# A change to a kernel

A Trainium2 kernel in raw Bass. Each change is traced through the code before it is run; then its result is given, and at the end why.

## The inputs

From the reference program:

~~~python
D_MODEL = 1024
BATCH = 1
SEQ = 512
DEPTH = 2
CONF_WIDTH = 512
CONF_KERNEL = 31
SC_WIDTH = 512
SC_KERNEL = 3
MLA_HEADS = 8
QK_NOPE = 64
QK_ROPE = 32
V_HEAD = 64
Q_LORA = 384
KV_LORA = 256
MLA_WIDTH = MLA_HEADS * V_HEAD
ROPE_THETA = 10000.0
Q_BLOCK = 128
N_BRANCH = 3
LN_EPS = 1e-5
RMS_EPS = 1e-6
DEEPNORM_ALPHA = (2 * DEPTH) ** 0.25
DEEPNORM_BETA = (8 * DEPTH) ** -0.25
ADA_SCALE = 0.5
IN_SIZES = (2 * CONF_WIDTH, CONF_WIDTH, 3 * SC_WIDTH, SC_WIDTH, Q_LORA, KV_LORA, QK_ROPE, MLA_WIDTH, N_BRANCH * D_MODEL)
D_IN = 2 * CONF_WIDTH + CONF_WIDTH + 3 * SC_WIDTH + SC_WIDTH + Q_LORA + KV_LORA + QK_ROPE + MLA_WIDTH + N_BRANCH * D_MODEL
CTX_LEN = 256
GRID_W = 64
N_MIXERS = 2
EXPAND = 2
D_INNER = EXPAND * D_MODEL
MLSTM_HEADS = 4
MLSTM_HEAD_DIM = D_INNER // MLSTM_HEADS
CHUNK = 64
CONV_K = 3
FOURIER_GROUPS = 8
FOURIER_GROUP_DIM = D_INNER // FOURIER_GROUPS
N_MLSTM_LAYERS = (DEPTH + 1) // 2
N_FOURIER_LAYERS = DEPTH // 2
EPS = 1e-6
H = MLSTM_HEADS
def setup_inputs(seed=0):
    out = dict(first_inputs(seed))
    for name, value in second_inputs(seed + 1).items():
        if name != "x":
            out[name + "_2"] = value
    return out
def setup_inputs(seed=0):
    import zlib
    import numpy as np
    out = dict(_drawn_inputs(seed))
    spreads = {}
    factors = {'b_ada': 8.0,
     'conv_a_w': 2.808,
     'conv_a_b': 8.0,
     'ln_a_g': 8.0,
     'ln_a_b': 8.0,
     'q_norm_g': 8.0,
     'kv_norm_g': 8.0,
     'w_uq': 8.0,
     'w_ukv': 4.372,
     'w_c_out': 4.558,
     'm_conv_b_2': 3.446,
     'm_b_i_2': 8.0}
    for name, (base, spread) in spreads.items():
        noise = np.random.default_rng([zlib.crc32(name.encode()), seed]).standard_normal(out[name].shape)
        drawn = base * np.exp(spread * noise) if base else spread * noise
        out[name] = __import__('jax').numpy.asarray(drawn.astype(out[name].dtype))
    for name, factor in factors.items():
        out[name] = (out[name] * factor).astype(out[name].dtype)
    return out
~~~

## The kernel

This version passes the check below. Parts that the changes do not touch are left out, as marked.

~~~python
from contextlib import ExitStack
import numpy as np
import concourse.bass as bass
from concourse import mybir
F32 = mybir.dt.float32
F32R = mybir.dt.float32r
I32 = mybir.dt.int32
ACT = mybir.ActivationFunctionType
ALU = mybir.AluOpType
AX = mybir.AxisListType.X
D = 1024
KT = D // 128
S = 512
# ... lines 14 to 31 left out
FG = 8
FD = E2 // FG
# ... lines 34 to 41 left out
ADA_PARTS = 3 * D // S
# ... lines 43 to 66 left out
NVEC = _at
class Count:
# ... lines 69 to 76 left out
    def also(self, *label):
        assert label not in self.at, label
        self.at[label] = self.n
    def when(self, *label):
        return self.known[label] if self.known is not None else 1
def program(nc, io, known):
    ctx = ExitStack()
    with ctx:
        base = (nc.sbuf_base + 63) // 64 * 64
        names = [0]
        def at(offset, shape, dtype=F32):
            names[0] += 1
            return nc.alloc_sbuf_tensor_at(f"t{names[0]}_{offset}", list(shape), dtype, offset=base + offset)
        def sem(name):
            return ctx.enter_context(nc.semaphore(name))
        KB = 1024
        R_H, R_U, R_W = 0, 16 * KB, 48 * KB
        R_ADA, R_L, R_B = 84 * KB, 92 * KB, 122 * KB
        R_T, R_Q, R_V, R_C = 138 * KB, 148 * KB, 180 * KB, 196 * KB
        T = 2 * KB
# ... lines 97 to 124 left out
        ident, mask, ones = (at(R_C + T + 512 * i, [128, 128]) for i in range(3))
        vec = at(R_C + 2 * T, [128, NVEC])
# ... lines 127 to 131 left out
        ada = at(o_small + 384, [128, 5, 3 * KT])
# ... lines 133 to 142 left out
        banks = [ctx.enter_context(nc.psum_tensor(f"bank{i}", [128, 512], F32)) for i in range(8)]
        x_park = nc.dram_tensor("x_park", [KT, 128, S], F32, kind="Internal").ap()
        pe_done, act_done, dve_done = sem("pe_done"), sem("act_done"), sem("dve_done")
        weights_hi, weights_lo = sem("weights_hi"), sem("weights_lo")
# ... lines 147 to 150 left out
        c_landed, vec_landed, consts_landed, pos_landed = (sem(f"{n}_landed") for n in ("c", "vec", "consts", "pos"))
# ... lines 152 to 190 left out
        fyH, fyL = at(84 * KB, [128, 16, S], F32R), at(116 * KB, [128, 16, S], F32R)
# ... lines 192 to 196 left out
        f_yH, f_yL = at(F0 + 8 * KB, [128, 4, 256], F32R), at(F0 + 12 * KB, [128, 4, 256], F32R)
# ... lines 198 to 201 left out
        assert F0 + 24 * KB + 1056 <= R_C + T
        xm_park = nc.dram_tensor("xm_park", [MH, NC, 128, SEQ], F32, kind="Internal").ap()
        xc_park = nc.dram_tensor("xc_park", [MH, NC, 128, S], F32, kind="Internal").ap()
        s_park = nc.dram_tensor("s_park", [MH, 4, 128, SEQ], F32, kind="Internal").ap()
        ctx_landed, dft_landed, mask_landed = sem("ctx_landed"), sem("dft_landed"), sem("mask_landed")
        xm_parked, xc_parked = ([sem(f"{n}_parked{i}") for i in range(2)] for n in ("xm", "xc"))
        s_parked, xc_low = sem("s_parked"), sem("xc_low")
        xm_back, xc_back, s_back = sem("xm_back"), sem("xc_back"), sem("s_back")
        A_STORED = [("x", 0, 0), ("gates", 0), ("x", 0, 1), ("x", 0, 2), ("x", 0, 3)]
        for h in range(MH):
            A_STORED += [("x", h + 1, 0)] if h + 1 < MH else []
            A_STORED += [("q", h, 0), ("q", h, 1), ("k", h, 0), ("k", h, 1)]
            A_STORED += [("gates", h + 1)] + [("x", h + 1, c) for c in (1, 2, 3)] if h + 1 < MH else []
        A_ORDER = [("gates", 0), *(("x", 0, c) for c in range(NC))]
        for h in range(MH):
            more = h + 1 < MH
            queries, keys = [("q", h, 0), ("q", h, 1)], [("k", h, 0), ("k", h, 1)]
            ahead = [("x", h + 1, c) for c in ((1,) if h else (1, 2))] if more else []
            A_ORDER += [("x", h + 1, 0)] if more else []
            A_ORDER += ahead + queries + keys if h == 0 else queries + ahead + keys
            A_ORDER += ([("x", h + 1, 2), ("gates", h + 1), ("x", h + 1, 3)] if h else [("x", 1, 3), ("gates", 1)]) if more else []
        AB = {key: BASE_A + i for i, key in enumerate(A_ORDER)}
        A_SOURCE = [BASE_A + A_STORED.index(key) for key in A_ORDER]
        def B_Z(h): return BASE_B + PER_HEAD_B * h
        def B_W(h): return BASE_B + PER_HEAD_B * h + 8
        def B_FU(g): return BASE_F + (4 * g - 2 if g else 0)
        def B_FZ(g): return BASE_F + 4 * g + (4 if g + 1 < FG else 2)
        B_FO = BASE_F + 4 * FG
        F_BANK = (2, 3, 7)
        PAIR_A, PAIR_B, PAIR_C = (0, 2), (1, 3), (4, 5)
        QUERY_BANK = (PAIR_A, PAIR_B, PAIR_C, PAIR_A)
        KEY_BANK = (PAIR_B, PAIR_A)
        S_BANK = (PAIR_B, PAIR_A)
        def X_BANK(h, c): return (PAIR_A, PAIR_B, PAIR_C, PAIR_A)[c] if h == 0 else PAIR_B if (h, c) == (1, 1) else PAIR_C
        V_BANK = (6, 7, 2, 3, 6, 7)
        W_BANK = (0, 1, 6, 7)
        GQ, GK, GV = 0, NC, 2 * NC
        CONTEXT_PART = {5: range(4), 6: range(4, 6), 7: range(6, KT)}
        cp, ca, cd = (Count(known and known[i]) for i in range(3))
        p, a, d = cp.mark, ca.mark, cd.mark
        P, A, Dn = cp.when, ca.when, cd.when
        def V(name, l=0, j=0, n=1):
            return vec[:, VEC[name, l] + j:VEC[name, l] + j + n]
        block = ctx.enter_context(nc.Block())
        def B_QL(l): return PER_LAYER * l
        def B_KVL(l): return PER_LAYER * l + 3
        def B_KR(l): return PER_LAYER * l + 5
        def B_UQ(l): return PER_LAYER * l + 6
        def B_UKV(l): return PER_LAYER * l + 9
        def B_A(l): return PER_LAYER * l + 11
        def B_B(l): return PER_LAYER * l + 19
        def B_AG(l): return PER_LAYER * l + 35
        def B_CG(l): return PER_LAYER * l + 39
        def B_Y(l): return PER_LAYER * l + 43
        def B_O(l): return PER_LAYER * l + 79
        UNITS = [(i, h) for i in range(4) for h in range(HEADS)]
        def units_of(step): return 0 if step == 0 else 1 if step < 23 else 2 if step < 28 else 0
        ADA_PAIR = [[(1, 0, 1), (3, 1, 4)], [(2, 1, 2), (2, 2, 3)]]
        ADA_STEPS = sorted([*range(12), *range(0, 12, 3)])
        ADA_LATE, ADA_FEW, ADA_DENSE = 39, 12, 49
        ADA_AT = ADA_STEPS + [ADA_LATE + m * (ADA_DENSE - ADA_LATE) // ADA_FEW for m in range(ADA_FEW)]
        ADA_AT += [ADA_DENSE + m * 27 // (16 * (ADA_PARTS - 1) - ADA_FEW) for m in range(16 * (ADA_PARTS - 1) - ADA_FEW)]
        ADA_COLUMNS = {15: 0, **{ADA_AT[16 * g + 15] + 3: g for g in range(1, ADA_PARTS)}}
        def ada_block(l, g, n):
            return g * 16 + n if l == 0 else 96 + g * 8 + n // 2
        UKV_BLOCKS = [B_UKV(l) + k for l in range(L1) for k in range(2)]
        def by_head(raw): return raw[:].rearrange("p (h t c) -> p h t c", h=HEADS, t=2)
        @block.sync
        def _(sp):
            def first_ada(k):
                sp.dma_start(ada_first[k][:], io["w_ada"][2 * k:2 * k + 2].rearrange("t p c -> p t c")).then_inc(ada_first_landed[k], 16)
            sp.dma_start(c_in[:], io["c_cols"]).then_inc(c_landed, 16)
            first_ada(1)
            first_ada(3)
            for r in range(RING):
                sp.dma_start(w_raw[r][:], io["blocks"][r]).then_inc(raw_landed[r], 16)
            sp.dma_start(vec[:], io["vectors"]).then_inc(vec_landed, 16)
# ... lines 279 to 292 left out
            def load_block(b, slot):
                sp.wait_ge(weights_lo, b + 1)
# ... lines 295 to 312 left out
            for n, source in enumerate(A_SOURCE):
                b = BASE_A - RING + n
                sp.wait_ge(weights_lo, b + 1)
# ... lines 316 to 319 left out
        @block.gpsimd
        def _(pool):
            def low_part(b, slot):
# ... lines 323 to 326 left out
                low.then_inc(weights_lo, 1)
            def key_value_low(b):
# ... lines 329 to 334 left out
                low.then_inc(weights_lo, 1)
# ... lines 336 to 360 left out
        @block.scalar
        def _(act):
            split = [0]
            def split_to(n):
                while split[0] < min(n, NBLOCKS):
# ... lines 366 to 369 left out
                    elif b >= RING:
                        act.wait_ge(pe_done, P("block", b - RING))
# ... lines 372 to 399 left out
            def u_high(l, j):
                act.wait_ge(dve_done, Dn(l, "u", j))
                if l and j == 0:
                    act.wait_ge(pe_done, P("block", B_Y(l - 1) + 35))
# ... lines 404 to 415 left out
            def norm_std(cols, n, label, tmp=tmp, bank=3):
                act.wait_ge(pe_done, P(*label, "sq", n - 1))
                act.activation(tmp[2][:, 0:cols], banks[bank][:, 0:cols], ACT.Sqrt, bias=eps_rms[:], scale=1.0 / (128 * n))\
# ... lines 419 to 423 left out
            for l in range(L1):
# ... lines 425 to 435 left out
                def evac(dst, bank, label, step, func=ACT.Copy, **kw):
                    act.wait_ge(pe_done, P(*label))
                    act.activation(dst, bank, func, **kw).then_inc(act_done, a(*label))
# ... lines 439 to 636 left out
                for j in range(KT):
# ... lines 638 to 643 left out
                    if l < L1 - 1:
                        continue
# ... lines 646 to 653 left out
                    if j in (5, 6):
                        for i in CONTEXT_PART[j]:
                            norm_high(cH2, i, CTX, ada[:, 3, i:i + 1], ("nc",), ctx_tmp)
# ... lines 657 to 663 left out
                if l == L1 - 1:
                    for i in CONTEXT_PART[7]:
                        norm_high(cH2, i, CTX, ada[:, 3, i:i + 1], ("nc",), ctx_tmp)
# ... lines 667 to 674 left out
            norm_std(S, KT, ("n0",), bank=5)
            for j in range(KT // 2):
                layer_out(L1 - 1, j)
            for j in range(KT):
                norm_high(uH, j, S, ada[:, 2, j:j + 1], ("n0",))
# ... lines 680 to 745 left out
            for h in range(MH):
# ... lines 747 to 786 left out
                if h == MH - 1:
                    act.wait_ge(pe_done, P("gate_k", h, NC - 1))
                    for bank, lo, hi in ((banks[6], 0, CTX), (banks[7], CTX, SEQ)):
                        act.activation(g_in[0:8, lo:hi], bank[64:72, 0:hi - lo], ACT.Copy).then_inc(act_done, a())
                        act.activation(g_z[32:40, lo:hi], bank[96:104, 0:hi - lo], ACT.Copy).then_inc(act_done, a("g_low", lo))
                if more:
# ... lines 793 to 809 left out
                    continue
                for i in range(4):
                    score_out(h, i)
                    if i == 0:
# ... lines 814 to 816 left out
                        act.activation(g_e[0:8, :], g_e[0:8, :], ACT.Ln, bias=ones[0:8, 0:1]).then_inc(act_done, a("g_ln"))
# ... lines 818 to 821 left out
            for h in range(MH):
# ... lines 823 to 830 left out
                def weights_dir(i):
# ... lines 832 to 841 left out
                    ca.also("w_dir", h, i)
# ... lines 843 to 910 left out
            for j in range(KT):
                norm_high(uH, j, S, ada[:, 4, j:j + 1], ("n1",))
# ... lines 913 to 925 left out
            def fz_evac(g):
# ... lines 927 to 930 left out
                for c in range(2):
                    act.wait_ge(pe_done, P("fz", g, c))
                    if g:
                        act.wait_ge(dve_done, Dn("f_yL", g - 1, c))
                    act.activation(f_s[c][:], banks[c][:], ACT.Tanh, scale=0.5).then_inc(act_done, a("fz", g, c))
                    split_to(B_FZ(g) + c + 1 + RING)
            def fy_high(g):
                for c in range(2):
                    act.wait_ge(dve_done, Dn("fy", g, c))
                    act.activation(fyH[:, 2 * g + c, :], f_s[c][:], ACT.Copy, scale=0.5).then_inc(act_done, a("fyH", g, c))
            fu_evac(0)
            fy_evac(0)
            for g in range(FG):
                if g + 1 < FG:
                    fu_evac(g + 1)
                fz_evac(g)
                if g + 1 < FG:
                    fy_evac(g + 1)
                fy_high(g)
            for j in range(KT):
                act.wait_ge(pe_done, P("f_out", j))
# ... lines 952 to 959 left out
        @block.vector
        def _(dve):
# ... lines 962 to 973 left out
            dve.memset(ones[:], 1.0).then_inc(dve_done, d())
# ... lines 975 to 981 left out
            def first_ada_part(part, tiles=KT):
# ... lines 983 to 994 left out
                cd.also("ada_first", part)
            def ada_out(row, bias, first, n, at=0):
                dve.tensor_tensor(ada[:, row, first:first + n], banks[7][:, at + first:at + first + n],
                                  V("b_ada", bias, first, n), ALU.add).then_inc(dve_done, d())
            made = [0]
            def products(block):
                l, at = divmod(block, PER_LAYER)
                while made[0] < 16 * ADA_PARTS * (l + 1):
# ... lines 1003 to 1007 left out
                    _, col, _ = ADA_PAIR[l][which]
# ... lines 1009 to 1044 left out
            def first_half(half):
# ... lines 1046 to 1048 left out
                cd.also("first_out", half)
                wd()
                dve.tensor_scalar(scale1[:, 0, 4 * half:4 * half + 4], ada[:, 0, KT + 4 * half:KT + 4 * half + 4], 1.0, None, ALU.add)\
# ... lines 1052 to 1058 left out
            def norm_scales(row, g):
                wd()
                dve.tensor_scalar(scale1[:, 0, :], ada[:, row, KT:2 * KT], 1.0, None, ALU.add).then_inc(dve_done, d())
# ... lines 1062 to 1084 left out
            def context_parts(js):
                norm_parts(ctx_x, cH2, cL2, js, CTX, lambda i: ada[:, 3, i:i + 1], ("nc",), ctx_tmp)
            def gate_over_alpha(l):
                gate = ada[:, l, 2 * KT:3 * KT]
                wd()
                dve.tensor_scalar(gate, gate, 1.0 / ALPHA, None, ALU.mult).then_inc(dve_done, d())
            def input_scales(l):
                wd()
                dve.tensor_scalar(scale1[:, 1, :], ada[:, l, KT:2 * KT], 1.0, None, ALU.add).then_inc(dve_done, d())
# ... lines 1094 to 1098 left out
                dve.tensor_tensor(scale1[:, 1, :], scale1[:, 1, :], ada[:, l, 0:KT], ALU.add).then_inc(dve_done, d(l, "input_scales"))
# ... lines 1100 to 1104 left out
            def spread_gates(h):
                b = AB["gates", h]
                dve.wait_ge(weights_lo, b + 1)
# ... lines 1108 to 1115 left out
                cd.also("gate_w", h)
            for l in range(L1):
                for j in range(KT + 2 if l == 0 else 0):
# ... lines 1119 to 1125 left out
                    if j < KT:
                        if j >= 3:
                            wd(l, "uL", j - 3)
                        dve.tensor_scalar(tmp[U_TMP[j % 3]][:], x[:, j, :], scale1[:, 0, j:j + 1], ada[:, l, j:j + 1],
# ... lines 1130 to 1165 left out
                if l == 0:
# ... lines 1167 to 1169 left out
                    cd.also("first_gate")
# ... lines 1171 to 1174 left out
                def rotate(dst, bank, *label):
                    wd()
                    dve.tensor_tensor(tmp[3][64:96, :], bank[64:96, :], rope[64:96, :], ALU.mult).then_inc(dve_done, d())
                    dve.tensor_tensor(tmp[4][64:96, :], bank[96:128, :], rope[96:128, :], ALU.mult).then_inc(dve_done, d())
# ... lines 1179 to 1271 left out
                for j in range(NA):
# ... lines 1273 to 1296 left out
                    def mid(j=j):
# ... lines 1298 to 1301 left out
                        cd.also(l, "bsilu", j)
# ... lines 1303 to 1313 left out
                for j in range(NA):
# ... lines 1315 to 1321 left out
                    cd.also(l, "csilu", j)
# ... lines 1323 to 1343 left out
                for j in range(KT):
# ... lines 1345 to 1348 left out
                    if j % 2 == 0:
                        continue
# ... lines 1351 to 1365 left out
                for which, (bias, _, row) in enumerate(ADA_PAIR[l]):
                    ada_out(row, bias, 0, 3 * KT, 3 * KT * which)
                cd.also("ada_out", l)
# ... lines 1369 to 1372 left out
                for j in range(KT):
# ... lines 1374 to 1377 left out
                    dve.scalar_tensor_tensor(x[:, j, :], banks[j % 2][:], ada[:, l, 2 * KT + j:2 * KT + j + 1], held[:, j, :], ALU.mult, ALU.add)\
# ... lines 1379 to 1405 left out
            norm_parts(x, uH, uL, range(KT), S, lambda j: ada[:, 2, j:j + 1], ("n0",), ready=lambda j: (L1 - 1, "y", j))
# ... lines 1407 to 1409 left out
            def conv(h, c, first=0, last=12):
# ... lines 1411 to 1430 left out
                if last == len(order):
                    cd.also("conv", h, c)
# ... lines 1433 to 1444 left out
            for h in range(MH):
# ... lines 1446 to 1459 left out
                for e in range(NC):
                    latents, context = KEY_BANK[e % 2]
                    wa("kcH", h, e)
                    for k, (bank, lo, hi) in enumerate(((banks[latents], CTX, SEQ), (banks[context], 0, CTX))):
                        dve.scalar_tensor_tensor(kL[:, e, lo:hi], bank[:, 0:hi - lo], DH ** -0.5, kH[:, e, lo:hi].bitcast(F32),
# ... lines 1465 to 1482 left out
            for bank, lo, hi in ((banks[6], 0, CTX), (banks[7], CTX, SEQ)):
                wa("g_low", lo)
                dve.scalar_tensor_tensor(g_in[0:8, lo:hi], bank[0:8, 0:hi - lo], V("m_b_i")[0:8, :], g_in[0:8, lo:hi],
                                         ALU.add, ALU.add).then_inc(dve_done, d())
                dve.scalar_tensor_tensor(g_z[0:8, lo:hi], bank[32:40, 0:hi - lo], V("m_b_f")[32:40, :], g_z[32:40, lo:hi],
# ... lines 1488 to 1520 left out
            def diag(h, i):
# ... lines 1522 to 1526 left out
                cd.also("w_diag", h, i)
            def weigh(h, i):
# ... lines 1529 to 1555 left out
                cd.also("p_sum", h, i)
            for h in range(MH):
# ... lines 1558 to 1629 left out
                for j in range(KT):
# ... lines 1631 to 1635 left out
                    dve.scalar_tensor_tensor(x[:, j, :], banks[W_BANK[j % 4]][:], ada[:, 2, 2 * KT + j:2 * KT + j + 1], x[:, j, :],
# ... lines 1637 to 1640 left out
            norm_parts(x, uH, uL, range(KT), S, lambda j: ada[:, 4, j:j + 1], ("n1",))
            def fu_parts(g):
                for c in range(2):
                    wa("f_uH", g, c)
                    low(f_uL[:, c, :], banks[c][:], f_uH[:, c, :], "f_uL", g, c)
            def fy_parts(g):
                for t in range(4):
                    wa("f_yH", g, t)
                    low(f_yL[:, t, :], banks[F_BANK[t % 3]][:, 0:256], f_yH[:, t, :], "f_yYL", g, t)
            def fz_parts(g):
                wa("f_b", g)
                n = HP - 1
                wd()
                dve.tensor_tensor(f_t[:, 0, 0:n], banks[4][:, 0:n], f_b[:, 0:n], ALU.subtract).then_inc(dve_done, d())
                dve.tensor_tensor(f_t[:, 1, 0:n], banks[4][:, 0:n], f_b[:, 0:n], ALU.add).then_inc(dve_done, d())
                wd()
                for k in range(2):
                    dve.tensor_copy(f_t[:, k, n:S], f_t[:, 1 - k, 1:n - 1][:, ::-1]).then_inc(dve_done, d())
                wd()
                dve.tensor_copy(f_t[0:1, 1, 0:n], banks[6][0:1, 0:n]).then_inc(dve_done, d())
                dve.tensor_copy(f_t[0:1, 1, n:S], banks[6][0:1, 1:n - 1][:, ::-1]).then_inc(dve_done, d("f_sym", g))
                for c in range(2):
                    wa("fz", g, c)
                    twice_sigmoid_times(f_s[c][:], f_s[c][:], banks[c][:], "fz", g, c)
                    wd()
                    dve.tensor_tensor(f_s[c][:], f_s[c][:], f_t[:, c, :], ALU.mult).then_inc(dve_done, d("fy", g, c))
            def fy_low(g):
                for c in range(2):
                    wa("fyH", g, c)
                    low_of(0.5, fyL[:, 2 * g + c, :], f_s[c][:], fyH[:, 2 * g + c, :], "f_yL", g, c)
            fu_parts(0)
            fy_parts(0)
            for g in range(FG):
                if g + 1 < FG:
                    fu_parts(g + 1)
                fz_parts(g)
                if g + 1 < FG:
                    fy_parts(g + 1)
                fy_low(g)
            for j in range(KT):
                wp("f_out", j)
                dve.scalar_tensor_tensor(x[:, j, :], banks[j % 2][:], ada[:, 4, 2 * KT + j:2 * KT + j + 1], x[:, j, :],
                                         ALU.mult, ALU.add).then_inc(dve_done, d("x3", j))
            wa("nf", "std")
            dve.reciprocal(f_rstd[:], f_rstd[:]).then_inc(dve_done, d())
            wd()
            for j in range(KT):
                dve.scalar_tensor_tensor(x[:, j, :], x[:, j, :], V("norm_f", 0, j), f_rstd[:], ALU.mult, ALU.mult)\
                    .then_inc(dve_done, d("out", j))
        @block.tensor
        def _(pe):
            def product(out, wh, wl, xh, xl, start, stop):
                pe.matmul(out, wh, xh, start=start, stop=False)
                pe.matmul(out, wh, xl, start=False, stop=False)
                return pe.matmul(out, wl, xh, start=False, stop=stop)
            def w_at(b, s):
                h, lo = w_hi[b % RING], w_lo[b % RING]
                return h[:, s * 128:(s + 1) * 128], lo[:, s * 128:(s + 1) * 128]
            def chunk(out, tiles, label, ends=()):
                for n, (b, s, xh, xl) in enumerate(tiles):
                    if n == 0 or b != tiles[n - 1][0]:
                        pe.wait_ge(weights_lo, b + 1)
                    wh, wl = w_at(b, s)
                    mm = product(out, wh, wl, xh, xl, n == 0, n == len(tiles) - 1)
                    if b in ends and n + 1 < len(tiles) and tiles[n + 1][0] != b:
                        mm.then_inc(pe_done, p("block", b))
                mm.then_inc(pe_done, p(*label))
                if tiles[-1][0] in ends:
                    cp.also("block", tiles[-1][0])
                for b in ends:
                    pair_columns(b)
            def u_chunk(bank, b, label):
                chunk(bank[:], [(b, k, uH[:, k, :], uL[:, k, :]) for k in range(KT)], label, (b,))
            def first_chunks(out, b, labels, ready, xh=uH, xl=uL, middle=None):
                for k in range(KT):
                    if k == KT // 2 and middle:
                        middle()
                    pe.wait_ge(dve_done, ready(k))
                    for n, bank in enumerate(out):
                        if k == 0:
                            pe.wait_ge(weights_lo, b + n + 1)
                        wh, wl = w_at(b + n, k)
                        mm = product(bank[:], wh, wl, xh[:, k, :], xl[:, k, :], k == 0, k == KT - 1)
                        if k == KT - 1:
                            mm.then_inc(pe_done, p(*labels[n]))
                            cp.also("block", b + n)
            def ada_columns(part, sums, taken):
                for which, acc in enumerate(sums):
                    for j in range(4):
                        o = 24 * which + 4 * part + j
                        mm = pe.matmul(banks[7][:, o:o + 1], acc[:, 128 * j:128 * (j + 1)], ones[:, 0:1], start=True, stop=True)
                mm.then_inc(taken, 1)
            def gate_columns(part):
                pe.wait_ge(dve_done, Dn("first_out", 1))
                pe.wait_ge(dve_done, Dn("ada_first", part))
                ada_columns(part, [tmp[4]], gate_taken)
            def pair_columns(b):
                l, n = divmod(b, PER_LAYER)
                if l < L1 and n in ADA_COLUMNS:
                    g = ADA_PARTS * l + ADA_COLUMNS[n]
                    pe.wait_ge(ada_sums, 16 * (g + 1))
                    if n == 15:
                        pe.wait_ge(dve_done, Dn("ada_out", 0) if l else Dn("first_gate"))
# ... lines 1744 to 1749 stand in the diff
                pe.wait_ge(weights_lo, b + 1)
                for k in range(KT):
                    product(banks[2 + c][:, 0:CTX], *w_at(b, k), cH2[:, k, :], cL2[:, k, :], k == 0, k == KT - 1)
            def norm_sums(js, cols, label, tmp=tmp, bank=3):
                for j in js:
                    pe.wait_ge(act_done, A(*label, "sq", j))
                    tile = sq_t[j % 3] if tmp is sq_t else tmp[j % 2]
                    pe.matmul(banks[bank][:, 0:cols], ones[:], tile[:, 0:cols], start=(j == 0), stop=(j == KT - 1))\
                        .then_inc(pe_done, p(*label, "sq", j))
            def first_scale(half):
                part, k0 = 2 + half, half * KT // 2
                if half:
                    pe.wait_ge(act_done, A("ada_row", 0))
                for k in range(k0, KT):
                    if k % 2 == 0:
                        pe.wait_ge(ada_first_landed[4 * part + k // 2], 16)
                    mm = pe.matmul(banks[6][0:1, :], c_act[:, k, 0:1], ada_first[4 * part + k // 2][:, k % 2, :],
                                   start=(k == k0), stop=(k == KT - 1))
                mm.then_inc(pe_done, p("ada_row", half))
                pe.wait_ge(dve_done, Dn("ada_first", half))
                for j in range(4):
                    o = 4 * half + j
                    pe.matmul(banks[7][:, o:o + 1], ada_acc[half][0][:, 128 * j:128 * (j + 1)], ones[:, 0:1], start=True, stop=True)
                if half:
                    pe.wait_ge(dve_done, Dn("ada_first", part))
                pe.wait_ge(act_done, A("ada_row", half))
                for j in range(4):
                    o = 4 * part + j
                    if half:
                        pe.matmul(banks[7][:, o:o + 1], tmp[4][:, 128 * j:128 * (j + 1)], ones[:, 0:1], start=True, stop=False)
                    mm = pe.matmul(banks[7][:, o:o + 1], ada_row[0:1, 128 * j:128 * (j + 1)], ones[0:1, 0:1], start=not half, stop=True)
                mm.then_inc(pe_done, p("ada_columns", half))
# ... lines 1782 to 1787 stand in the diff
                if l:
                    u_chunk(banks[4], B_QL(l) + 2, (l, "q_lat", 2))
                pe.wait_ge(act_done, A(l, "q_lat", 1))
                u_chunk(banks[1], B_KVL(l), (l, "kv_lat", 0))
                if l == 0:
                    gate_columns(4)
                for j in range(3):
                    pe.wait_ge(act_done, A(l, "q_lat_sq", j))
                    sum_rows(banks[2], tmp[j % 2][:], 3, j, (l, "q_sq", j))
                pe.wait_ge(act_done, A(l, "q_lat", 0))
                u_chunk(banks[0], B_KVL(l) + 1, (l, "kv_lat", 1))
                if l == 0:
                    gate_columns(5)
                pe.wait_ge(act_done, A(l, "kv_lat", 0))
                u_chunk(banks[1], B_KR(l), (l, "k_rope"))
                pe.wait_ge(act_done, A(l, "q_std"))
                for j in range(2):
                    pe.wait_ge(act_done, A(l, "kv_lat_sq", j))
                    sum_rows(banks[2], tmp[j % 2][:], 2, j, (l, "kv_sq", j))
                pe.wait_ge(dve_done, Dn(l, "qnL", 2))
                for h in range(HEADS):
                    if h >= 4:
                        pe.wait_ge(act_done, A(l, "q", h - 4))
                        pe.wait_ge(dve_done, Dn(l, "q_pe", h - 4))
                    elif h == 2:
                        pe.wait_ge(act_done, A(l, "kv_lat", 1))
                    elif h == 3:
                        pe.wait_ge(dve_done, Dn(l, "k_rope"))
                    tiles = [(B_UQ(l) + (3 * h + k) // 8, (3 * h + k) % 8, qnH[:, k, :], qnL[:, k, :]) for k in range(3)]
                    ends = [B_UQ(l) + i for i in range(3) if 3 * h <= 8 * i + 7 < 3 * h + 3]
                    chunk(banks[Q_BANK[h % 4]][:], tiles, (l, "q", h), ends)
                pe.wait_ge(dve_done, Dn(l, "knL", 1))
                b = B_UKV(l)
                for n in range(HEADS // 2):
# ... lines 1822 to 1825 left out
                    chunk(banks[KV_BANK[n % 2]][:], [(b + k, n, knH[:, k, :], knL[:, k, :]) for k in range(2)], (l, "k", n))
                for t in range(4):
                    pe.wait_ge(act_done, A(l, "v", t - 2) if t >= 2 else A(l, "k", 5 + 2 * t))
                    for k in range(2):
                        vh, vl = (w[(b + k) % RING][:, HEADS * NOPE:] for w in (w_hi, w_lo))
                        xh, xl = knH[:, k, t * 128:(t + 1) * 128], knL[:, k, t * 128:(t + 1) * 128]
                        mm = product(banks[KV_BANK[t % 2]][:], xh, xl, vh, vl, k == 0, k == 1)
                    mm.then_inc(pe_done, p(l, "v", t))
                cp.also("block", b)
                cp.also("block", b + 1)
# ... lines 1836 to 1946 left out
                cp.also(l, "a_mean")
# ... lines 1948 to 1954 left out
                for q in range(4):
# ... lines 1956 to 1959 left out
                    for c in range(2):
                        jj = 2 * q + c
                        for k in range(3):
# ... lines 1963 to 1973 left out
                            chunk(banks[2 + n % 5][:], [(b, 4 * half + i, xh[:, i, :], xl[:, i, :]) for i in range(NA)],
# ... lines 1975 to 1977 left out
                for j in range(2, KT):
                    pe.wait_ge(dve_done, Dn(l, "r", j - 2))
                    chunk(banks[j % 2][:], [(B_O(l) + j, k, mH[:, k, :], mL[:, k, :]) for k in range(KT)], (l, "wo", j), (B_O(l) + j,))
# ... lines 1981 to 1989 left out
            def pair(b, slots, lat, con, bank_pair, label, free, end):
# ... lines 1991 to 1993 left out
                pe.wait_ge(weights_lo, b + 1)
                for n, s in enumerate(slots):
                    wh, wl = w_at(b, s)
                    first, last = n == 0, n == len(slots) - 1
                    product(banks[latents][:], wh, wl, *lat(n), first, last)
                    mm = product(banks[context][:, 0:CTX], wh, wl, *con(n), first, last)
                mm.then_inc(pe_done, p(*label))
                if end:
                    cp.also("block", b)
# ... lines 2003 to 2012 left out
            gates_n = [0]
            def xm(h, c):
                if h == 0:
                    free = [(act_done, A("xm", 0, 0))] if c == 3 else []
                elif h == 1 and c < 3:
                    free = [(act_done, A("xm", *((0, 2), (0, 1), (1, 0))[c]))]
                elif c == 0:
                    free = [(act_done, A("xm", h - 1, 3))]
                elif c == 1 and h > 1:
                    free = [(dve_done, Dn("qcL", h - 1, 2))]
                elif c == 3 and h == 1:
                    free = [(dve_done, Dn("qcL", 0, 2))]
                else:
                    free = [(act_done, A("xm", h, c - 1))]
                pair(AB["x", h, c], range(KT), lambda k: (uH[:, k, :], uL[:, k, :]), lambda k: (cH2[:, k, :], cL2[:, k, :]),
                     X_BANK(h, c), ("xm", h, c), free, True)
            def gate_x(h, c):
                free = [(dve_done, Dn("xmL", h, c))]
                if c == 0:
                    free.append((dve_done, Dn("gate_w", h)))
                gate(GV + c, (xmH[:, CTX:], xmL[:, CTX:]), (xmH[:, 0:CTX], xmL[:, 0:CTX]), ("gate_x", h, c), free)
                if c == 0 and h:
                    cp.also("block", AB["gates", h])
            def gate_q(h, e):
                gate(GQ + e, (qH[:, e, :], qL[:, e, :]), (qcH[:], qcL[:]), ("gate_q", h, e), [(dve_done, Dn("qcL", h, e))])
            def gate_k(h, e):
                gate(GK + e, (kH[:, e, CTX:], kL[:, e, CTX:]), (kH[:, e, 0:CTX], kL[:, e, 0:CTX]), ("gate_k", h, e),
                     [(dve_done, Dn("kL", h, e, 1))])
            def projected(name, h, e, free):
                xcl = lambda k: (xcH[:, k, CTX:], xcL[:, k, CTX:])
                xcc = lambda k: (xcH[:, k, 0:CTX], xcL[:, k, 0:CTX])
                pair(AB[name, h, e // 2], [4 * (e % 2) + k for k in range(NC)], xcl, xcc, QUERY_BANK[e] if name == "q" else KEY_BANK[e % 2],
                     (name, h, e), free, e % 2 == 1)
            pe.wait_ge(act_done, A(L1 - 1, "x_std"))
# ... lines 2047 to 2052 stand in the diff
                    mm = product(banks[c][:], *w_at(AB["x", 0, c], k), uH[:, k, :], uL[:, k, :], k == 0, k == KT - 1)
                    if k == KT - 1:
                        mm.then_inc(pe_done, p("xm", 0, c))
                        cp.also("block", AB["x", 0, c])
            for c in (2, 3):
                xm(0, c)
                gate_x(0, c - 2)
            for h in range(MH):
                more = h + 1 < MH
                if more:
                    xm(h + 1, 0)
                    if h == 0:
                        gate_x(0, 2)
                        xm(1, 1)
                        xm(1, 2)
                gate_x(h, NC - 1)
                b = AB["q", h, 0]
                for k in range(NC):
                    pe.wait_ge(xc_low, NC * h + k + 1)
                    for e in range(3 if h else 2):
                        if k == 0:
                            pe.wait_ge(weights_lo, b + e // 2 + 1)
                            if e == 0:
                                pe.wait_ge(act_done, A("s", h - 1, 3) if h else A("xm", 0, 3))
                            elif e == 1:
                                pe.wait_ge(act_done, A("s", h - 1, 2) if h else A("xm", 1, 1))
                            else:
                                pe.wait_ge(act_done, A("xm", h + 1, 0) if more else A("xm", h, 3))
                        latents, context = QUERY_BANK[e]
                        w = w_at(b + e // 2, 4 * (e % 2) + k)
                        product(banks[latents][:], *w, xcH[:, k, CTX:], xcL[:, k, CTX:], k == 0, k == NC - 1)
                        mm = product(banks[context][:, 0:CTX], *w, xcH[:, k, 0:CTX], xcL[:, k, 0:CTX], k == 0, k == NC - 1)
                        if k == NC - 1:
                            mm.then_inc(pe_done, p("q", h, e))
                            if e == 1:
                                cp.also("block", b)
# ... lines 2089 to 2105 left out
                for i in range(4):
# ... lines 2107 to 2109 left out
                    for k in range(NC):
                        qh, ql = qH[:, k, 128 * i:128 * (i + 1)], qL[:, k, 128 * i:128 * (i + 1)]
                        product(banks[latents][:], qh, ql, kH[:, k, CTX:], kL[:, k, CTX:], k == 0, k == NC - 1)
                        mm = product(banks[context][:, 0:CTX], qh, ql, kH[:, k, 0:CTX], kL[:, k, 0:CTX], k == 0, k == NC - 1)
# ... lines 2114 to 2135 left out
            for h in range(MH):
# ... lines 2137 to 2147 left out
                def turn(i):
                    pe.wait_ge(dve_done, Dn("p_sum", h, i))
                    pe.wait_ge(dve_done, Dn("ptL", h, i - 1) if i else Dn("vL", h, 3))
                    for t in range(6):
                        bank, o = (banks[2], t) if t < 2 else (banks[3], t - 2)
                        mm = pe.transpose(bank[:, 128 * o:128 * (o + 1)], p_sum[:, 128 * t:128 * (t + 1)], ident[:])
                    mm.then_inc(pe_done, p("p_t", h, i))
                def weighted_values(i):
                    pe.wait_ge(dve_done, Dn("ptL", h, i))
                    pe.wait_ge(dve_done, Dn("h_c", h, i - 2) if i >= 2 else Dn("vL", h, 5))
                    for t in range(6):
                        mm = product(banks[4 + i % 2][:], ptH[:, 128 * t:128 * (t + 1)], ptL[:, 128 * t:128 * (t + 1)],
# ... lines 2160 to 2182 left out
                o_chunk(h, 1)
                weighted_values(0)
                turn(1)
                z_chunk(h, 1)
                weighted_values(1)
                turn(2)
                o_chunk(h, 2)
                weighted_values(2)
                turn(3)
                z_chunk(h, 2)
                weighted_values(3)
                o_chunk(h, 3)
                turn_back(0)
                turn_back(1)
                z_chunk(h, 3)
                turn_back(2)
                turn_back(3)
                for c in range(NC):
                    pe.wait_ge(dve_done, Dn("yL", h, c))
                    for j in range(4):
                        b = B_W(h) + j // 2
                        if c == 0:
                            if j < 2:
                                pe.wait_ge(*((dve_done, Dn("z_gate", h, 3)) if j else (act_done, A("o", h, 3))))
                            pe.wait_ge(weights_lo, b + 1)
                        wh, wl = w_at(b, 4 * (j % 2) + c)
                        mm = product(banks[W_BANK[j]][:], wh, wl, yH[:, c, :], yL[:, c, :], c == 0, c == NC - 1)
                        if c == NC - 1:
                            mm.then_inc(pe_done, p("out", h, j))
                            if j % 2:
                                cp.also("block", b)
                for j in range(4, KT):
                    pe.wait_ge(dve_done, Dn("x2", h, j - 4))
                    b = B_W(h) + j // 2
# ... lines 2217 to 2222 stand in the diff
                    u_chunk(banks[c], B_FU(g) + c, ("fu", g, c))
            def st1(g):
                pe.wait_ge(dve_done, Dn("f_uL", g, 1))
                for t in range(4):
                    if g or t >= 3:
                        pe.wait_ge(dve_done, Dn("f_yYL", g, 0) if t == 3 else Dn("f_yYL", g - 1, 3 if t == 0 else t))
                    for k in range(2):
                        mm = product(banks[F_BANK[t % 3]][:, 0:256], f_uH[:, k, 128 * t:128 * (t + 1)], f_uL[:, k, 128 * t:128 * (t + 1)],
                                     dft1H[:, k, :], dft1L[:, k, :], k == 0, k == 1)
                    mm.then_inc(pe_done, p("st1", g, t))
            def st2(g):
                pe.wait_ge(dve_done, Dn("f_yYL", g, 3))
                if g:
                    pe.wait_ge(dve_done, Dn("f_sym", g - 1))
                for bank, part, table in ((4, 0, 0), (5, 1, 4), (6, 1, 0)):
                    for t in range(4):
                        mm = product(banks[bank][:, 0:HP], f_yH[:, t, 128 * part:128 * (part + 1)], f_yL[:, t, 128 * part:128 * (part + 1)],
                                     dft2H[:, table + t, :], dft2L[:, table + t, :], t == 0, t == 3)
                mm.then_inc(pe_done, p("st2", g))
            def fz(g):
                for c in range(2):
                    pe.wait_ge(dve_done, Dn("f_uL", min(g + 1, FG - 1), c))
                    if g + 1 == FG:
                        pe.wait_ge(dve_done, Dn("fz", g - 1, c))
                    u_chunk(banks[c], B_FZ(g) + c, ("fz", g, c))
            first_chunks(banks[0:2], B_FU(0), [("fu", 0, c) for c in range(2)], lambda k: Dn("n1", "uL", k))
            pe.wait_ge(dve_done, Dn("dftL"))
            st1(0)
            for g in range(FG):
                if g + 1 < FG:
                    fu(g + 1)
                st2(g)
# ... lines 2255 to 2266 stand in the diff
    return np.ascontiguousarray(np.asarray(v).reshape(-1, 128).T)
def tiles_of(w):
    k, n = w.shape
    return w.reshape(k // 128, 128, n // 128, 128).transpose(2, 0, 1, 3)
def block_of(tiles):
    b = np.zeros((128, BLK), np.float32)
    for i, t in enumerate(tiles):
        b[:, i * 128:(i + 1) * 128] = t
    return b
def layer_blocks(g, l):
    w = g["w_in"][l]
    sizes = (2 * WA, WA, 3 * WA, WA, QL, KVL, ROPE, WA, 3 * D)
    off = np.concatenate([[0], np.cumsum(sizes)])
    part = {n: w[:, off[i]:off[i + 1]] for i, n in enumerate(("a", "ag", "b", "bg", "q", "kv", "kr", "cg", "mg"))}
    swap = np.r_[ROPE // 2:ROPE, 0:ROPE // 2]
    out = [block_of(t) for t in tiles_of(part["q"])] + [block_of(t) for t in tiles_of(part["kv"])]
    kr = np.zeros((D, 128), np.float32)
    kr[:, 64:96], kr[:, 96:128] = part["kr"], part["kr"][:, swap]
    out += [block_of(t) for t in tiles_of(kr)]
    uq = g["w_uq"][l].reshape(QL, HEADS, NOPE + ROPE)
    uq = np.concatenate([uq, uq[:, :, NOPE:][:, :, swap]], axis=2).reshape(QL, HEADS * 128)
    t = tiles_of(uq).reshape(-1, 128, 128)
    out += [block_of(t[8 * i:8 * i + 8]) for i in range(3)]
    out += [g["w_ukv"][l][:128], g["w_ukv"][l][128:]]
    a = tiles_of(part["a"])
    for j in range(NA):
        out += [block_of(a[NA + j]), block_of(a[j])]
    b, bg = tiles_of(part["b"]), tiles_of(part["bg"])
    for j in range(NA):
        out += [block_of(b[j]), block_of(b[2 * NA + j]), block_of(b[NA + j]), block_of(bg[j])]
    out += [block_of(t) for t in tiles_of(part["ag"])] + [block_of(t) for t in tiles_of(part["cg"])]
    mg = tiles_of(part["mg"])
    ya, yb, yc = (tiles_of(g[n][l]) for n in ("w_a_out", "w_b_out", "w_c_out"))
    for q in range(4):
# ... lines 2301 to 2338 left out
def second_blocks(g):
# ... lines 2340 to 2364 left out
    order = np.concatenate([np.r_[0:128, 128, 255:128:-1] + FD * q for q in range(FG)])
# ... lines 2366 to 2368 left out
    for q in range(FG):
        seq += [u[2 * q + 2], u[2 * q + 3]] if q + 1 < FG else []
# ... lines 2371 to 2391 left out
def layout(inputs):
# ... lines 2393 to 2396 left out
    ada = [w.reshape(KT, 128, ADA_PARTS, S).transpose(2, 0, 1, 3) for w in (*g["w_ada"], *g["w_ada_2"])]
    ada = np.concatenate([a.reshape(-1, 128, S) for a in (ada[0], np.stack([ada[1], ada[3]], axis=1), ada[2])])
    cs = np.stack([g["c"][0], g["c_2"][0], g["c_ctx_2"], g["c"][0]], axis=-1)
    out = {
# ... lines 2401 to 2405 left out
        "w_ada": ada,
# ... lines 2407 to 2411 left out
def kernel(**inputs):
# ... lines 2413 to 2420 left out
    _, counts = build(None)
    nc, _ = build(counts)
    r = run_bass_kernel_spmd(nc, [arrays], core_ids=[0])
    return np.ascontiguousarray(r.results[0]["out"].reshape(D, S).T)[None]
~~~

## The check

Each version is built for the chip and then run in the instruction-level simulator with its race detector on. The run must end, and the outputs must be finite and agree with the reference within bounds. A version can fail by a data race, a semaphore race, a deadlock, NaN or inf, wrong values, a read of memory that it has not written, or a refusal by the build. The simulator fills memory that was never written with NaN and refuses most reads of bytes that still belong to an earlier tile. The race detector takes semaphore waits and drains, with what follows from them, as order. Queue order serves between TensorE's matmuls and transposes, except in the row-tile case below; on another engine it does not order a compute instruction's write after an earlier compute instruction's read, whatever the distance. It also counts as data races, when nothing orders them, two engines on one PSUM bank and 32-partition quadrant, reads included; two matmuls from different row tiles of one tiling mode into one bank and quadrant; and two Pool instructions in which different Q7 cores both read or both write the same 16 partitions, the cores being counted from each operand's start partition. A wait on an engine's compute instruction covers its earlier compute instructions. Most reads of SBUF or PSUM bytes last written under another tensor's name are refused, padding included.

## Change 1, to the kernel above

~~~diff
--- before.py
+++ after.py
@@ -1744,6 +1744,9 @@
                     ada_columns(g % ADA_PARTS, ada_acc[g % 2], ada_taken)
             def sum_rows(bank, tile, n, j, label):
                 pe.matmul(bank[:], ones[:], tile, start=(j == 0), stop=(j == n - 1)).then_inc(pe_done, p(*label))
+            def keep_busy(bank, n):
+                for _ in range(n):
+                    pe.matmul(banks[bank][:], ones[:], vec[:, 0:512], start=True, stop=True)
             def context_tile(c):
                 b = AB["x", 0, c]
                 pe.wait_ge(dve_done, Dn("nc", "uL", KT - 1))
@@ -1782,6 +1785,8 @@
             pe.wait_ge(dve_done, Dn("c_act"))
             first_scale(0)
             for l in range(L1):
+                if l:
+                    keep_busy(5, 7)
                 first = [banks[0], banks[1], banks[4]][:2 if l else 3]
                 first_chunks(first, B_QL(l), [(l, "q_lat", j) for j in range(3)],
                              lambda k: Dn(l, "uL", k), middle=(lambda: first_scale(1)) if l == 0 else None)
@@ -2047,6 +2052,7 @@
             context_tile(0)
             context_tile(1)
             norm_sums(range(KT), S, ("n0",), sq_t, 5)
+            keep_busy(7, 7)
             for k in range(KT):
                 pe.wait_ge(dve_done, Dn("n0", "uL", k))
                 for c in range(2):
@@ -2217,6 +2223,7 @@
                     chunk(banks[W_BANK[j % 4]][:], [(b, 4 * (j % 2) + c, yH[:, c, :], yL[:, c, :]) for c in range(NC)], ("out", h, j),
                           (b,) if j % 2 else ())
             norm_sums(range(KT), S, ("n1",), sq_t)
+            keep_busy(7, 7)
             def fu(g):
                 for c in range(2):
                     pe.wait_ge(dve_done, Dn("fz", g - 2, c) if g >= 2 else Dn("f_uL", 0, c))
@@ -2255,12 +2262,24 @@
                 fz(g)
                 if g + 1 < FG:
                     st1(g + 1)
-            pe.wait_ge(dve_done, Dn("f_yL", FG - 1, 1))
+            pe.wait_ge(dve_done, Dn("f_yL", FG - 2, 1))
             for j in range(KT):
                 if j >= 2:
                     pe.wait_ge(dve_done, Dn("x3", j - 2))
                 b = B_FO + 2 * j
-                chunk(banks[j % 2][:], [(b + k // 8, k % 8, fyH[:, k, :], fyL[:, k, :]) for k in range(16)], ("f_out", j), (b, b + 1))
+                if j:
+                    chunk(banks[j % 2][:], [(b + k // 8, k % 8, fyH[:, k, :], fyL[:, k, :]) for k in range(16)], ("f_out", j), (b, b + 1))
+                    continue
+                for k in range(16):
+                    if k % 8 == 0:
+                        pe.wait_ge(weights_lo, b + k // 8 + 1)
+                    if k >= 14:
+                        pe.wait_ge(dve_done, Dn("f_yL", FG - 1, k - 14))
+                    mm = product(banks[0][:], *w_at(b + k // 8, k % 8), fyH[:, k, :], fyL[:, k, :], k == 0, k == 15)
+                    if k == 7:
+                        mm.then_inc(pe_done, p("block", b))
+                mm.then_inc(pe_done, p("f_out", 0))
+                cp.also("block", b + 1)
             norm_sums(range(KT), S, ("nf",), f_s)
     return cp.at, ca.at, cd.at
 def columns(v):
~~~

### Trace

**Step 1. The hunks in order.**
- `keep_busy(bank, n)` is new: n matmuls of `ones[:]` against `vec[:, 0:512]` into a whole bank, start and stop both set, no increment.
- `keep_busy(5, 7)` at the top of layer l = 1, bank 5.
- `keep_busy(7, 7)` after the `n0` sums, bank 7.
- `keep_busy(7, 7)` after the `n1` sums, bank 7.
- The last projection: the wait before it moves from `f_yL` (7, 1) to `f_yL` (6, 1). Tile j = 0 gets its own loop into bank 0, with waits for k = 14 and 15. Tiles 1..7 keep `chunk`.

**Step 2. Are the operands of `keep_busy` legal and written?**
`ones` is [128, 128] F32 and is already the stationary operand of `norm_sums`. `vec` is [128, NVEC] F32, filled by one DMA from `io["vectors"]`. The output is 512 fp32, one bank, which the Trainium skill's PSUM page sets as the limit for a matmul. The slice needs NVEC of at least 512; the `VEC` table is left out, so that cannot be confirmed. Vector-engine work long before these points reads `V("b_ada", ...)`, so waits on that engine should carry the landing of `vec`, though its own wait on `vec_landed` is in left-out lines. `norm_f` is still read from `vec` at the very end, so the bytes stay in use under that name. No printed line contradicts the operands.

**Step 3. Does bank 5 at layer 1 still have a reader?**
Layer 0 last uses bank 5 in the merge, `banks[2 + n % 5]`. The following `wo` chunks read `mH[:, k, :], mL[:, k, :]` for all k, and those merged tiles are formed from the evacuated banks. The tensor engine must have waited for tile 7 before those chunks, although that wait is among left-out lines. The loop then waits on `Dn(l, "r", j - 2)` up to j = 7, which on the Vector engine comes after the merge. Later work in bank 5 begins behind `keep_busy` in TensorE order. The bank is free as far as the printed lines go.

**Step 4. Does bank 7 after `n0` still have a reader?**
The Vector reader is `ada_out`, with `ADA_PAIR[1]` = rows 2 and 3. `context_tile` waits on `Dn("nc", "uL", KT - 1)`, and the context norm uses `ada[:, 3, ...]`, so it follows both `ada_out` calls; a wait on an engine's compute instruction covers its earlier compute instructions. On ScalarE, `norm_sums` has waited on `A("n0", "sq", 7)`. The gate accumulation in banks 6 and 7 begins afterwards with `gate_x(0, 0)`. Its start flags are in left-out lines; `gates_n = [0]` stands below them. Both `ada_out` reads of the old contents are ordered here.

**Step 5. Bank 7 after `n1`?**
`W_BANK[7 % 4]` is 7, read by the Vector instruction that makes `x[:, 7, :]` for h = 3. `norm_sums` waits on `A("n1", "sq", 7)`, and that square needs the finished x tile 7, so the bank read is behind it. The next user is `st1(0)` at t = 2, `F_BANK[2]` = 7, on the same TensorE queue with start set. Ordered.

**Step 6. The last projection: are its inputs ready?**
`f_yL` g, c is the write of `fyL[:, 2 * g + c, :]`. The wait on (6, 1) therefore covers k = 0..13. The new `pe.wait_ge(dve_done, Dn("f_yL", FG - 1, k - 14))` covers k = 14 and 15. `fy_low` itself does `wa("fyH", g, c)`, so the high halves follow too. The inputs are covered.

**Step 7. Are the block marks kept?**
At k = 7 `p("block", b)` is marked, at the end `p("f_out", 0)`, and `cp.also("block", b + 1)`. `chunk` with ends (b, b + 1) made the same three. `pair_columns` does nothing there, since l is at least L1. No waiter loses its count.

**Step 8. Is bank 0 free when k = 0 writes it?**
The old wait on `f_yL` (7, 1) also guarded bank 0, so its removal has to be followed. The last tensor sequence at g = 7 is `st2(7)`, then `fz(7)`: `u_chunk(banks[0], ...)` and `u_chunk(banks[1], ...)`, marked `("fz", 7, 0)` and `("fz", 7, 1)`. Next comes the loop for j = 0, writing `banks[0]` again.

Readers of the `fz` result in bank 0 for g = 7:
- ScalarE: `act.activation(f_s[c][:], banks[c][:], ACT.Tanh, scale=0.5)`, after `P("fz", 7, 0)`.
- Vector: `twice_sigmoid_times(f_s[c][:], f_s[c][:], banks[c][:], "fz", g, c)`, after `wa("fz", 7, 0)`.

The Vector order is: g = 6 runs `fu_parts(7)`, `fz_parts(6)`, `fy_parts(7)`, `fy_low(6)`; then g = 7 runs `fz_parts(7)`, `fy_low(7)`. So `f_yL` (6, 1) is the end of `fy_low(6)`, ahead of `fz_parts(7)`. Meeting it says nothing about the Vector read of bank 0 at g = 7. Under the old wait, `fy_low(7)` came after `fz_parts(7)`.

**Step 9. Does another wait order that read?**
For j = 0, `if j >= 2` adds nothing. The remaining waits before k = 14 are `weights_lo` at b + 1 and b + 2. Those are Pool increments behind ScalarE splits. `split_to(B_FZ(g) + c + 1 + RING)` runs ahead of use by RING blocks, so the split of block `B_FO` (offset 32) need not follow the tanh of (7, 0), whose own call reaches 31 + RING. In any case the Pool's increments do not depend on the Vector read of bank 0. The waits inside `fz(7)`, on `f_uL` (7, c) and `fz` (6, c), precede it. The wait at k = 14 does depend on it, but by then 14 k-tiles, 42 matmuls, have been issued into bank 0.

So the k = 0 matmul with start set writes bank 0 over all four quadrants while the Vector read, and likely the tanh, is unordered with it. The PSUM page of the Trainium skill says the chip does not arbitrate such a pair but raises a collision error. The data is also lost: the gate values of group 7 would be overwritten by partial sums.

**Step 10. Bank 1 and the later tiles.**
Tile j = 1 uses bank 1 after j = 0 has waited on `f_yL` (7, 1), which is behind all of `fz_parts(7)`. Tile 2 onward waits on `x3`. Only bank 0 is exposed. No cycle arises: `fz_parts(7)` needs only `st2(7)` and `fz(7)`, already issued.

**Step 11. Forecast.**
The `keep_busy` additions appear ordered, with the width of `vec` one unseen point among others. The bank 0 overwrite lacks an order on every schedule, between a TensorE write and a Vector read in one bank and quadrant. Wrong values would be the consequence, but the race detector should report first: a data race on PSUM bank 0.

Verdict before the run: it fails with a data race (chance of passing: 4 in 100).

### Result

The version failed with a data race.

~~~text
PsumBankConflict: PSUM bank conflict (core 0): PE WRITE(bank0) and the earlier Activation READ(bank0) both use PSUM bank 0, partitions 0-31, and nothing orders them: the earlier instruction is Activation instruction #1405 and engine PE is only synchronized with Activation instructions through #1403.
Prior Instruction I-4795 : ACT Activation wait:S[dve_done]>=2070 out=[dt.float32@t177_193696_225_set:[[512, 128], [1, 512]]] in=[dt.float32@bank0_set:[[512, 128], [1, 512]], 0, 0.5, 0] func=ActivationFunctionType.Tanh  update:S[act_done]++1
Current Instruction I-21103 :  PE Matmult wait:S[weights_lo]>=291 out=[dt.float32@bank0_set:[[512, 128], [1, 512]]] in=[dt.float32r@t163_86016_211_set:[[8192, 128], [1, 512]], dt.float32r@t9_69632_57_set:[[1024, 128], [1, 128]]] start_tensor_calc=True stop_tensor_calc=False tile_size=(128, 128) tile_position=(0, 0) 
~~~

## Trying a fix

Steps 8 and 9 found this: ScalarE's Tanh (Activation #1405) reads bank 0, while the first `f_out` matmul, waiting on `weights_lo` >= 291, is ordered only through #1403. Waiting on `Dn("fz", FG - 1, 0)` orders both bank readers and keeps the early start.

~~~diff
--- before.py
+++ after.py
@@ -2263,5 +2263,5 @@
                 if g + 1 < FG:
                     st1(g + 1)
-            pe.wait_ge(dve_done, Dn("f_yL", FG - 2, 1))
+            pe.wait_ge(dve_done, Dn("fz", FG - 1, 0))
             for j in range(KT):
                 if j >= 2:
~~~

The Vector engine waits for the tanh of (7, 0) before the product that reads bank 0, and its mark follows `f_yL` (6, 1), so k = 0..13 stay covered. `fz(7)` itself frees bank 0 by the same kind of mark. The mark needs only `st2(7)` and `fz(7)`, both issued earlier, so no cycle arises. The body of `twice_sigmoid_times` is unseen; a later fault hidden by this one is the small remaining risk. Chance of passing: 93 in 100.

The patched version passed the check.

The pass confirms that `Dn("fz", FG - 1, 0)` orders both readers of bank 0; the patched version was not run on a chip. The patch cures the fault. It gives up the overlap of the first `f_out` matmuls with `fz_parts(7)` up to that mark and keeps it with the rest and `fy_low(7)`. The "needs only" of step 10 and of the fix's forecast is too narrow, though no cycle arises: the mark also follows `wa("f_b", g)` and `wa("fz", g, c)`, on ScalarE. The body of `twice_sigmoid_times` was unseen, as the forecast said.

## Why change 1 failed

The rule, from the check's text: accesses of two engines to one PSUM bank and 32-partition quadrant need an order, reads included. Before the change, `Dn("f_yL", FG - 1, 1)` protected bank 0 as well as the operands, because `fy_low(7)` follows `fz_parts(7)`.

A run on a chip could go wrong if the accesses overlap (not run): the PSUM page of the Trainium skill says such a collision raises an error and corrupts reads.

The trace in hindsight. The forecast was right. Steps 8 and 9 decided it and hold: `f_yL` (6, 1) comes ahead of `fz_parts(7)`, and the other waits add no order. Step 11 names only the Vector read, while the message names the tanh, which step 9 had as "likely the tanh"; both reads are unordered.

Steps 2 to 5 rested partly on left-out lines: the width and landing of `vec`, the merge evacuation, the gate flags and the squares of `n1`. The patched version keeps every `keep_busy` call, so the checker accepts them.

To carry over. When a wait is weakened to let an accumulation start early, check the output bank as well as the operands: find the last accesses to that bank by every other engine and see whether the weaker wait, or another wait before the write, still follows them.
